# A change to a kernel

A Trainium2 kernel in raw Bass. Each change is traced through the code before it is run; then its result is given, and at the end why.

## The inputs

From the reference program:

~~~python
D_MODEL = 1024
BATCH = 1
SEQ = 512
DEPTH = 2
N_META = 16
EXPAND = 2
D_INNER = EXPAND * D_MODEL
N_A = DEPTH // 2
N_B = DEPTH - N_A
GLA_HEADS = 4
GLA_DK_TOTAL = D_INNER // 2
GLA_HEAD_K = GLA_DK_TOTAL // GLA_HEADS
GLA_HEAD_V = D_INNER // GLA_HEADS
GLA_GATE_RANK = 16
GLA_GATE_NORMALIZER = 16.0
GLA_CHUNK = 16
GLA_IN_COLS = 2 * GLA_DK_TOTAL + D_INNER + GLA_GATE_RANK + D_INNER
FOX_HEADS = 16
FOX_HEAD_DIM = D_INNER // FOX_HEADS
FOX_BLOCK = 128
FOX_IN_COLS = 2 * D_INNER
KV_COLS = 2 * D_INNER + FOX_HEADS
RMS_EPS = 1e-6
NEG_INF = -1e30
kernel_name = "gla_fox_yoco_meta_hybrid"
_drawn_inputs = setup_inputs
def setup_inputs(seed: int = 0) -> dict:
    key = jax.random.key(seed)
    ks = jax.random.split(key, 16)
    f32 = jnp.float32
    nrm = lambda k, shape, scale: jax.random.normal(k, shape, f32) * scale
    return {
        "x": nrm(ks[0], (BATCH, SEQ, D_MODEL), 1.0),
        "meta_tokens": nrm(ks[1], (N_META, D_MODEL), 1.0),
        "norm_g": 1.0 + nrm(ks[2], (DEPTH, D_MODEL), 0.02),
        "gla_w_in": nrm(ks[3], (N_A, D_MODEL, GLA_IN_COLS), D_MODEL ** -0.5),
        "gla_w_gate_up": nrm(ks[4], (N_A, GLA_GATE_RANK, GLA_DK_TOTAL), GLA_GATE_RANK ** -0.5),
        "gla_b_gate": nrm(ks[5], (N_A, GLA_DK_TOTAL), 0.02),
        "gla_head_norm_g": 1.0 + nrm(ks[6], (N_A, GLA_HEAD_V), 0.02),
        "gla_w_out": nrm(ks[7], (N_A, D_INNER, D_MODEL), 0.5 * D_INNER ** -0.5),
        "kv_norm_g": 1.0 + nrm(ks[8], (D_MODEL,), 0.02),
        "fox_w_kv": nrm(ks[9], (D_MODEL, KV_COLS), D_MODEL ** -0.5),
        "fox_b_forget": nrm(ks[10], (FOX_HEADS,), 0.02),
        "fox_w_in": nrm(ks[11], (N_B, D_MODEL, FOX_IN_COLS), D_MODEL ** -0.5),
        "fox_w_out": nrm(ks[12], (N_B, D_INNER, D_MODEL), 0.5 * D_INNER ** -0.5),
        "final_norm_g": 1.0 + nrm(ks[13], (D_MODEL,), 0.02),
    }
def setup_inputs(seed=0):
    import zlib
    import numpy as np
    out = dict(_drawn_inputs(seed))
    spreads = {}
    factors = {'norm_g': 4.274,
     'gla_b_gate': 8.0,
     'gla_head_norm_g': 8.0,
     'kv_norm_g': 8.0,
     'fox_b_forget': 8.0,
     'final_norm_g': 2.746}
    for name, (base, spread) in spreads.items():
        noise = np.random.default_rng([zlib.crc32(name.encode()), seed]).standard_normal(out[name].shape)
        drawn = base * np.exp(spread * noise) if base else spread * noise
        out[name] = __import__('jax').numpy.asarray(drawn.astype(out[name].dtype))
    for name, factor in factors.items():
        out[name] = (out[name] * factor).astype(out[name].dtype)
    return out
~~~

## The kernel

This version passes the check below. Parts that the changes do not touch are left out, as marked.

~~~python
import concourse.bass as bass
from concourse import mybir
from contextlib import ExitStack
F32 = mybir.dt.float32
F32R = mybir.dt.float32r
I32 = mybir.dt.int32
ALU = mybir.AluOpType
ACT = mybir.ActivationFunctionType
AX = mybir.AxisListType
P = 128
D_MODEL = 1024
D_INNER = 2 * D_MODEL
# ... lines 13 to 15 left out
HALF = T // 2
KT = D_MODEL // P
# ... lines 18 to 20 left out
CH = 1024
GLA_HEADS = 4
GLA_DK, GLA_DV = D_INNER // 2 // GLA_HEADS, D_INNER // GLA_HEADS
CT, VT = GLA_DK // P, GLA_DV // P
# ... lines 25 to 29 left out
YT = D_INNER // P
EPS = 1e-6
LO_RING, HI_RING = 6, 4
# ... lines 33 to 62 left out
S0, NS = 2, 15
# ... lines 64 to 68 left out
FIRST_STRIPS = ["Q00", "Q01", "K00", "K01", "V00", "R00", "V01", "R01", "V02", "R02", "V03", "R03"]
GP = [(x, h) for h in range(1, GLA_HEADS) for x in "qkvrws"]
GP_STRIPS = {"q": ("Q", 0, 1), "k": ("K", 0, 1), "v": ("V", 1, 0), "r": ("R", 1, 0), "w": ("V", 3, 2), "s": ("R", 3, 2)}
GP_BANK = {1: 2, 6: 2, 7: 2, 2: 3, 5: 0, 3: 0, 4: 1}
GP_ORDER = []
for _n in range(len(GP)):
    GP_ORDER += [(1, _n)] + ([(3, _n - 1)] if _n else []) + [(p, _n) for p in (2, 6, 5, 7, 4)]
GP_ORDER += [(3, len(GP) - 1)]
GP_AT = {x: i + 1 for i, x in enumerate(GP_ORDER)}
T_AT = {0: 1, 2: 2, 1: 3, 3: 4}
GP_OUT, GP_OUT_W = ("11", "22", "21", "12"), ("22", "21", "11", "12")
def pair(x, h):
    return GP.index((x, h))
# ... lines 82 to 88 stand in the diff
                "V02", "G10", "G11", "R02", "X01", "A00", "V03", "A01", "X02", "R03", "A02", "X03"]
    first = [f"A{h - 1}3", f"X{h}0"]
    gates = [f"G{h + 1}{t}" for t in range(CT)] if h + 1 < GLA_HEADS else []
    return (first + gates + [f"X{h}1", f"A{h}0", f"A{h}1", f"X{h}2", f"A{h}2", f"X{h}3"]
            + ([f"A{h}3"] if h + 1 == GLA_HEADS else []))
def strassen(h):
    return S0 <= h < NS
# ... lines 96 to 131 left out
    elif _job[0] in "XG" or _job in ("K00", "LOWF"):
# ... lines 133 to 149 left out
CHUNKS = (FIRST_STRIPS + [c for n in range(len(GP)) for c in pair_chunks(n)] + [f"W{d}{half}" for d in range(KT) for half in "ab"]
# ... lines 151 to 153 left out
CHUNK = {c: n for n, c in enumerate(CHUNKS)}
def loaded(c):
    return c[0] != "e" and not (c[0] == "s" and c[2] in "456") and not (c[0] == "p" and c[3] == "e")
LOADED = [c for c in CHUNKS if loaded(c)]
AT = {c: n for n, c in enumerate(LOADED)}
LOADS = [sum(loaded(CHUNKS[m]) for m in range(n % LO_RING, n + 1, LO_RING)) for n in range(len(CHUNKS))]
# ... lines 160 to 177 left out
def program(nc, xT, consts, vecs, w_low, w_up, w_all, w_f, out, rows_out):
    with ExitStack() as c:
        def sb(name, shape, dt=F32, on=c):
            return on.enter_context(nc.sbuf_tensor(name, shape, dt))
        def sem(name):
            return c.enter_context(nc.semaphore(name))
# ... lines 184 to 195 left out
        with ExitStack() as one:
            y = sb("y", [P, YT, T], F32, one)
            raw = sb("raw", [P, LO_RING, CH], F32, one)
        y_lo = sb("y_lo", [P, YT, T], F32R)
        w_lo = sb("w_lo", [P, LO_RING, CH], F32R)
        w_hi = sb("w_hi", [P, HI_RING, CH], F32R)
# ... lines 202 to 206 left out
        with ExitStack() as one:
            rstd = sb("rstd", [P, T], F32, one)
        rstd_lo = sb("rstd_lo", [P, T], F32R)
# ... lines 210 to 213 left out
        th = sb("th", [P, 3, KT // 2, HALF], F32R)
# ... lines 215 to 218 left out
        with ExitStack() as one:
# ... lines 220 to 227 left out
            s2 = sb("s2", [P, CT, T], F32, one)
# ... lines 229 to 292 left out
        g_stack = y_lo[0:R_ALL, 12, :]
        up_stack = y_lo[0:R_ALL, 13:15, :].rearrange("p a n -> p (a n)")[:, 0:D_INNER // 2]
# ... lines 295 to 299 left out
        GP_X = {1: (part_of(xh, 0, 0), part_of(xl, 0, 0)), 2: (part_of(xh, 1, 0), part_of(xl, 1, 0)), 3: (part_of(xh, 1, 1), part_of(xl, 1, 1)),
                5: (th[:, 0], part_of(tl, 0, 0)), 6: (th[:, 1], part_of(tl, 0, 1)), 7: (th[:, 2], part_of(tl, 1, 0)),
                4: (part_of(xh, 0, 1), part_of(tl, 1, 1))}
        def four(ap):
            return ap.rearrange("p (k n) -> p k n", n=P)
# ... lines 305 to 313 stand in the diff
        def pair_to(n):
            x, h = GP[n]
# ... lines 316 to 371 left out
        h_loaded = [sem(f"h_loaded{k}") for k in range(KT)]
        w_loaded = [sem(f"w_loaded{n}") for n in range(LO_RING)]
        ones_loaded = sem("ones_loaded")
        first_loaded, set_hi, half_lo = (sem(n) for n in ("first_loaded", "set_hi", "half_lo"))
        vec_loaded, low_loaded, cst_loaded, up_loaded, f_loaded, stored = (
            sem(n) for n in ("vec_loaded", "low_loaded", "cst_loaded", "up_loaded", "f_loaded", "stored"))
        hi_made, lo_made = sem("hi_made"), sem("lo_made")
        job_done, half_done, sums_done, score_done, rtok_done, prob_done = (
            sem(n) for n in ("job_done", "half_done", "sums_done", "score_done", "rtok_done", "prob_done"))
        xh_made, xl_made, squared, added, rooted, rstd_made, rtok_made = (
            sem(n) for n in ("xh_made", "xl_made", "squared", "added", "rooted", "rstd_made", "rtok_made"))
        low_made, zeroed, stack_zeroed, g_stack_zeroed, glow_copied, glow_summed, glow_hi, glow_lo, up_lo, up_stacked = (
# ... lines 384 to 390 stand in the diff
        masked, ghi_made, glo_made, hsq_made, hacc_made, y_made, yn_made, yhi_made, ylo_made = (
            sem(n) for n in ("masked", "ghi_made", "glo_made", "hsq_made", "hacc_made", "y_made", "yn_made", "yhi_made", "ylo_made"))
        h_made, zh_made, zl_made, x2g_made, x2_normed, x2h_made, x2l_made = (
            sem(n) for n in ("h_made", "zh_made", "zl_made", "x2g_made", "x2_normed", "x2h_made", "x2l_made"))
        t_made, thi_made, tlo_made, sum_made, s1hi_made, s1lo_made, prod_done = (
            sem(n) for n in ("t_made", "thi_made", "tlo_made", "sum_made", "s1hi_made", "s1lo_made", "prod_done"))
        copied, out_made, y_kept, y_back = (sem(n) for n in ("copied", "out_made", "y_kept", "y_back"))
        sq_made, acc_made = sem("sq_made"), sem("acc_made")
        sum_hi, sum_lo = sem("sum_hi"), sem("sum_lo")
        norm_spread, diag_made = sem("norm_spread"), sem("diag_made")
        tail_summed, tail_rooted, tail_root, tail_diag, tail_spread, tail_turned, row_act, row_dve, stored_act = (
            sem(n) for n in ("tail_summed", "tail_rooted", "tail_root", "tail_diag", "tail_spread", "tail_turned", "row_act", "row_dve", "stored_act"))
        f_copied, f_sum, f_logit, f_act, cum_done, cum_made, sums_kept, sub_made, pads = (
            sem(n) for n in ("f_copied", "f_sum", "f_logit", "f_act", "cum_done",
                             "cum_made", "sums_kept", "sub_made", "pads"))
        sub_loaded = [sem(f"sub_loaded{b}") for b in range(NBLK)]
        kf_made, khi_made, klo_made, qhi_made, qlo_made, biased = (
            sem(n) for n in ("kf_made", "khi_made", "klo_made", "qhi_made", "qlo_made", "biased"))
        fvhi_made, fvlo_made, fsilu_made = (
            sem(n) for n in ("fvhi_made", "fvlo_made", "fsilu_made"))
        u_used, z_end_made, end_copied, end_sum, end_hi, end_lo, h_kept = (
            sem(n) for n in ("u_used", "z_end_made", "end_copied", "end_sum", "end_hi", "end_lo", "h_kept"))
        max_made, prob_made, inv_made, prob_scaled, ahi_made, alo_made, fy_made, zhi_made, zlo_made = (
            sem(n) for n in ("max_made", "prob_made", "inv_made", "prob_scaled", "ahi_made", "alo_made", "fy_made", "zhi_made", "zlo_made"))
        o_made, scaled, final_made, tail_done = (
            sem(n) for n in ("o_made", "scaled", "final_made", "tail_done"))
# ... lines 417 to 458 left out
        def wait_chunk_used(eng, n):
            name = CHUNKS[n]
            if name[0] == "p":
                eng.wait_ge(prod_done, GP_AT[({"a": 2, "e": 3, "b": 4}[name[3]], int(name[1:3]))])
            elif name[0] == "u":
                g, part = int(name[1]), int(name[2])
                if part < VH - 1:
                    eng.wait_ge(u_used, (VH - 1) * g + part + 1)
                else:
                    eng.wait_ge(job_done, JOB[f"u{g}"] + 1)
            elif name[0] in "rqe" and strassen(int(name[1:])):
                eng.wait_ge(prod_done, made(int(name[1:]), {"r": 2, "e": 3, "q": 4}[name[0]]))
            elif name[0] == "s":
                eng.wait_ge(prod_done, tail_made(int(name[1]), ("n1", "n", "m1", "m", "5", "6", "3")[int(name[2])]))
            elif name[0] not in "Ww":
                eng.wait_ge(job_done, JOB[name] + 1)
            elif name[2] == "b":
                eng.wait_ge(job_done, JOB[name[0:2]] + 1)
            else:
                eng.wait_ge(half_done, int(name[1]) + 1 if name[0] == "W" else KT + 1 + min(int(name[1]), 3))
# ... lines 479 to 482 left out
        def _(sp):
            def load(n):
                if n >= LO_RING:
                    wait_chunk_used(sp, n - LO_RING)
                sp.dma_start(raw[:, n % LO_RING, :], w_all[AT[CHUNKS[n]]]).then_inc(w_loaded[n % LO_RING], 16)
            for k in range(KT):
                sp.dma_start(hT[:, k, :], xT[:, k, :]).then_inc(h_loaded[k], 16)
                if k == 0:
                    sp.dma_start(raw[:, 0, 0:CH // 2], w_all[0, :, 0:CH // 2]).then_inc(first_loaded, 16)
                if k == 2:
                    sp.dma_start(raw[:, 0, CH // 2:CH], w_all[0, :, CH // 2:CH]).then_inc(w_loaded[0], 16)
            load(1)
            sp.dma_start(ones, consts[:, C_ONES:C_ALL]).then_inc(ones_loaded, 16)
            load(2)
            sp.dma_start(cst[:, 0:C_ONES], consts[:, 0:C_ONES]).then_inc(cst_loaded, 16)
            load(3)
            sp.dma_start(f_raw[:], w_f).then_inc(f_loaded, 16)
            sp.wait_ge(set_hi, 2)
            sp.wait_ge(g_stack_zeroed, 1)
            for r in (R_HI, R_MID):
# ... lines 503 to 522 stand in the diff
                else:
                    sp.wait_ge(g_cum, CT * GLA_HEADS + 1)
# ... lines 525 to 536 left out
            for n in range(4, len(CHUNKS)):
                if n in spread:
                    spread_sums(spread[n])
                if n == CHUNK["W2b"]:
                    sp.wait_ge(prod_done, len(GP_ORDER))
# ... lines 542 to 555 left out
                if n == back:
                    sp.wait_ge(prod_done, made(NS - 1, PRODUCTS[-1]))
# ... lines 558 to 560 left out
                if n == CHUNK[f"r{FOX_HEADS - 1}"] + LO_RING:
                    done(sp, f"r{FOX_HEADS - 1}")
                    sp.wait_ge(zhi_made, YT // 2 + 1)
# ... lines 564 to 570 stand in the diff
                sp.wait_ge(final_made, d // 2 + 1)
# ... lines 572 to 578 left out
        def _(pool):
            nc.gpsimd.memset(y_lo[0:R_ALL, 12:15, :].bitcast(F32), 0.0).then_inc(g_stack_zeroed, 1)
# ... lines 581 to 586 left out
            def first_weight_sums():
# ... lines 588 to 590 left out
                s2, s4 = raw[:, e % LO_RING, 0:CH // 2], raw[:, e % LO_RING, CH // 2:CH]
                for n in (r, q):
                    pool.wait_ge(w_loaded[n % LO_RING], 16 * LOADS[n])
# ... lines 594 to 597 left out
                nc.gpsimd.tensor_tensor(s2, s1_raw[:], w11, ALU.add).then_inc(sum_made, 1)
                pool.wait_ge(sum_made, 3)
                nc.gpsimd.tensor_tensor(s4, s2, w12, ALU.add).then_inc(sum_made, 1)
            def later_weight_sums(h):
                i = h - S0
                r, e = CHUNK[f"r{h}"], CHUNK[f"e{h}"]
                w11, w12 = raw[:, r % LO_RING, 0:CH // 2], raw[:, r % LO_RING, CH // 2:CH]
                s2, s4 = raw[:, e % LO_RING, 0:CH // 2], raw[:, e % LO_RING, CH // 2:CH]
                pool.wait_ge(sum_made, 4 * i + 2)
                wait_chunk_used(pool, e - LO_RING)
                nc.gpsimd.tensor_tensor(s2, s1_raw[:], w11, ALU.add).then_inc(sum_made, 1)
                pool.wait_ge(sum_made, 4 * i + 3)
# ... lines 610 to 628 stand in the diff
                if h + 1 < FOX_HEADS:
                    mask_sums(h + 1)
                if S0 < h + 2 < NS:
                    later_weight_sums(h + 2)
        @block.scalar
        def _(act):
            def split(n):
                if n >= len(CHUNKS):
                    return
                name = CHUNKS[n]
                if name[0] == "s" and name[2] in "456":
                    i = int(name[2]) - 4
                    act.wait_ge(sum_made, tail_sum(int(name[1]), (1, 3, 4)[i]))
                    wait_chunk_used(act, n - HI_RING)
                    nc.scalar.activation(w_hi[:, n % HI_RING, 0:SW], s_raw[:, i], ACT.Copy).then_inc(hi_made, 1)
                    return
                if name[0] == "s" and name[2] == "0":
# ... lines 646 to 652 stand in the diff
                            act.wait_ge(s3_sum, 16 * (int(name[1:3]) + 1))
                elif name[0] == "e":
                    act.wait_ge(sum_made, 4 * (int(name[1:]) - S0 + 1))
                else:
                    act.wait_ge(w_loaded[n % LO_RING], 16 * LOADS[n])
                    if name[0] == "q" and strassen(int(name[1:])):
# ... lines 659 to 664 stand in the diff
            hi_next = [CHUNK[f"W{KT - 1}b"] + AHEAD + 1]
            def split_to(name):
                while hi_next[0] <= CHUNK[name]:
                    split(hi_next[0])
# ... lines 669 to 681 left out
            for k in range(KT):
                act.wait_ge(h_loaded[k], 16)
                nc.scalar.activation(xh[:, k, :], hT[:, k, :], ACT.Copy, scale=vec[:, G_NORM0 + k:G_NORM0 + k + 1]).then_inc(xh_made, 1)
                if k == 0:
                    act.wait_ge(first_loaded, 16)
                    nc.scalar.activation(w_hi[:, 0, 0:CH // 2], raw[:, 0, 0:CH // 2], ACT.Copy).then_inc(set_hi, 1)
                if k == 2:
                    act.wait_ge(w_loaded[0], 16)
                    nc.scalar.activation(w_hi[:, 0, CH // 2:CH], raw[:, 0, CH // 2:CH], ACT.Copy).then_inc(hi_made, 1)
# ... lines 691 to 831 left out
            def y_high(h):
                act.wait_ge(score_done, GLA_HEADS)
# ... lines 834 to 836 left out
            def keep(n, i):
                act.wait_ge(prod_done, GP_AT[((1, 6, 7)[i], n)])
# ... lines 839 to 841 left out
            def s1_high(n):
                if n == len(GP):
                    return
                act.wait_ge(s1_sum, 16 * (n + 1))
                if n:
                    act.wait_ge(prod_done, GP_AT[(5, n - 1)])
                else:
                    done(act, "R03")
# ... lines 850 to 855 stand in the diff
                    nc.scalar.activation(part_of(xh, 0, 1), sums_raw[3], ACT.Copy).then_inc(xh_made, 1)
                else:
                    nc.scalar.activation(th[:, n], sums_raw[n], ACT.Copy).then_inc(xh_made, 1)
            def tokens_high(k, t):
                nc.scalar.activation(part_of(xh, k, t), part_of(hT, k, t), ACT.Copy).then_inc(xh_made, 1)
            for h in range(GLA_HEADS):
                if h == 0:
# ... lines 863 to 885 left out
                    gla_square(0, 0)
                    gla_values_hi(0, 1)
                    gate_log(1)
                    split(CHUNK["p00a"])
                    gla_gate(0, 2)
                    gla_square(0, 1)
                    gla_values_hi(0, 2)
                    token_sums_high(0)
# ... lines 894 to 900 stand in the diff
                    gla_square(0, 2)
# ... lines 902 to 908 left out
                    token_sums_high(3)
                    continue
                else:
# ... lines 912 to 967 stand in the diff
                if h + 1 < GLA_HEADS:
                    gate_abs(h + 1, 0)
# ... lines 970 to 976 stand in the diff
                    y_high(0)
# ... lines 978 to 987 stand in the diff
                gla_square(h, 1)
                gla_values_hi(h, 2)
                keep(n, 1)
                s1_high(n + 1)
# ... lines 992 to 998 stand in the diff
            gla_square(3, 3)
            head_sum_hi(3)
            split(CHUNK["W1a"])
            root("h3", GLA_DV)
            ahead("W0a")
            ahead("W0b")
# ... lines 1005 to 1021 left out
            def keys_hi(h):
                act.wait_ge(kf_made, h + 1)
                if h:
                    act.wait_ge(score_done, GLA_HEADS + NBLK * h)
# ... lines 1026 to 1279 left out
        def _(dve):
            def split(n):
                if n >= len(CHUNKS):
                    return
# ... lines 1284 to 1290 stand in the diff
                        wait_chunk_used(dve, n - LO_RING)
                        nc.vector.tensor_tensor(w_lo[:, n % LO_RING, 0:SW], s_raw[:, i - 4], w_hi[:, n % HI_RING, 0:SW].bitcast(F32), ALU.subtract).then_inc(lo_made, 1)
                        return
# ... lines 1294 to 1299 stand in the diff
                split(CHUNK[name] + AHEAD)
            lo_next = [CHUNK["u00"]]
            def split_to(name):
                while lo_next[0] <= CHUNK[name]:
                    split(lo_next[0])
                    lo_next[0] += 1
            def tt(out, a, b, op, made):
                nc.vector.tensor_tensor(out, a, b, op).then_inc(made, 1)
# ... lines 1308 to 1323 left out
            for k in range(KT):
                dve.wait_ge(xh_made, k + 1)
                nc.vector.scalar_tensor_tensor(xl[:, k, :], hT[:, k, :], vec[:, G_NORM0 + k:G_NORM0 + k + 1], xh[:, k, :].bitcast(F32),
                                               op0=ALU.mult, op1=ALU.subtract).then_inc(xl_made, 1)
# ... lines 1328 to 1368 left out
            def gate_logs(h):
                dve.wait_ge(g_act, 4 * h + 4)
                dve.wait_ge(g_min, 2 * h + 2)
                tt(s2[:], s2[:], s1[:], ALU.subtract, g_log)
            def gate_sum(h, t):
                dve.wait_ge(g_log, h + 1)
                nc.vector.tensor_tensor_scan(b_[:, t, :], reset, s2[:, t, :], 0.0, ALU.mult, ALU.add).then_inc(g_cum, 1)
# ... lines 1376 to 1506 left out
            def last_head_norm():
                h = GLA_HEADS - 1
# ... lines 1509 to 1512 left out
                                            ALU.mult).then_inc(yn_made, 2)
            def y_low(h):
# ... lines 1515 to 1547 stand in the diff
                if x != "a":
                    split(CHUNK[f"p{n:02d}{x}"])
                    return
                m = CHUNK[f"p{n:02d}a"]
                tt(w_lo[:, m % LO_RING, CH // 2:CH], raw[:, m % LO_RING, CH // 2:CH], w_hi[:, m % HI_RING, CH // 2:CH].bitcast(F32), ALU.subtract, lo_made)
            def pair_out(n, name):
                x, h = GP[n]
                a, b = pair_to(n)
                product, u, i = {"11": (2, u1, 0), "22": (5, u3[:], 2), "21": (4, u3[:], 2), "12": (3, u2, 1)}[name]
                dve.wait_ge(copied, 3 * n + i + 1)
                dve.wait_ge(prod_done, GP_AT[(product, n)])
# ... lines 1559 to 1569 left out
            def tokens_low(k, t, n):
                dve.wait_ge(xh_made, KT + n)
                tt(part_of(xl, k, t), part_of(hT, k, t), part_of(xh, k, t).bitcast(F32), ALU.subtract, xl_made)
            def token_sums_low(c, k, t, hi, n, used):
                dve.wait_ge(xh_made, KT + n)
                if used:
                    dve.wait_ge(xl_made, KT + used)
                dve.wait_ge(xn_made, KT + 4)
                tt(part_of(tl, k, t), sums_raw[c], hi.bitcast(F32), ALU.subtract, xl_made)
# ... lines 1579 to 1582 left out
            def token_sum(c):
                b11, b12, b21, b22 = (part_of(hT, k, t) for k in range(2) for t in range(2))
                if c == 0:
                    dve.wait_ge(xn_made, KT)
                    dve.wait_ge(glow_lo, 1)
                    dve.wait_ge(up_stacked, 16 * 3)
                    tt(sums_raw[0], b11, b12, ALU.subtract, xn_made)
                elif c == 2:
                    tt(sums_raw[2], b22, b12, ALU.subtract, xn_made)
                elif c == 1:
                    dve.wait_ge(xn_made, KT + 2)
                    nc.vector.scalar_tensor_tensor(sums_raw[1], sums_raw[2], -1.0, b11, op0=ALU.mult, op1=ALU.subtract).then_inc(xn_made, 1)
                else:
                    dve.wait_ge(xn_made, KT + 3)
                    tt(sums_raw[3], sums_raw[1], b21, ALU.add, xn_made)
# ... lines 1598 to 1602 left out
            for h in range(GLA_HEADS):
                if h == 0:
# ... lines 1605 to 1649 left out
                    gate_min(1, 0)
                    norm_tokens(KT - 1)
                    gate_min(1, 1)
                    token_sum(0)
                    gla_out(0, 0)
                    gla_values_lo(0, 1)
                    token_sum(2)
                    gla_gate(0, 2)
                    token_sum(1)
                    gla_out(0, 1)
                    gla_values_lo(0, 2)
                    head_add(0, 1)
                    token_sum(3)
                    gate_logs(1)
                    token_sums_low(1, 0, 1, th[:, 1], 3, 0)
                    first_low(0)
                    pair_low(0, "a")
                    done(dve, "R03")
                    tokens_low(0, 0, 4)
                    gla_gate(0, 3)
                    gla_out(0, 2)
                    gla_values_lo(0, 3)
                    tokens_low(1, 0, 5)
                    head_add(0, 2)
# ... lines 1674 to 1681 stand in the diff
                    else:
# ... lines 1683 to 1685 left out
                    pair_low(n, "b")
                    if h == 1:
# ... lines 1688 to 1693 stand in the diff
                    if h == 1:
                        gate_sum(h, 0)
                        gate_sum(h, 1)
                        difs_first(h)
                        difs_second(h)
                    pair_out(n, "22")
# ... lines 1700 to 1734 stand in the diff
                    mul_qc(h)
# ... lines 1736 to 1754 stand in the diff
                    gate_min(h + 1, 1)
                pair_out(n, "21")
                pair_out(n, "11")
                if h:
                    half_inverse(h - 1, 0)
                    half_inverse(h - 1, 1)
# ... lines 1761 to 1771 stand in the diff
                if h + 1 == GLA_HEADS:
                    y_low(1)
                else:
                    gate_logs(h + 1)
                    gate_sum(h + 1, 0)
# ... lines 1777 to 1780 left out
                gla_values_lo(h, 2)
# ... lines 1782 to 1787 stand in the diff
                    difs_first(h + 1)
                    difs_second(h + 1)
                pair_out(n, "22")
# ... lines 1791 to 1796 stand in the diff
            head_add(3, 2)
# ... lines 1798 to 1801 left out
            split(CHUNK["W1a"])
            inverse("h3", acc[:])
            ahead("W0a")
            ahead("W0b")
# ... lines 1806 to 1866 left out
            def weight_sums(h):
# ... lines 1868 to 1871 left out
                for n in (r, q):
                    dve.wait_ge(w_loaded[n % LO_RING], 16 * LOADS[n])
                if i:
                    dve.wait_ge(prod_done, made(h - 1, 5))
# ... lines 1876 to 1878 left out
            def first_sums(h):
                dve.wait_ge(prod_done, made(h, 6))
                dve.wait_ge(copied, 3 * len(GP) + h - S0 + 1)
# ... lines 1882 to 1886 left out
            def second_sums(h):
                dve.wait_ge(prod_done, made(h, 7))
# ... lines 1889 to 1893 left out
                dve.wait_ge(prod_done, made(h, 4))
                dve.wait_ge(out_made, output(h, "m"))
                tt(fkf[:, 0:HS], bank(2, 0, HS), fkf[:, 0:HS], ALU.add, out_made)
            def last_sum_of(h):
                dve.wait_ge(prod_done, made(h, 3))
                dve.wait_ge(out_made, output(h, "m"))
                tt(fsr(h)[:, HS:SEQ], bank(0, 0, HS), first, ALU.add, out_made)
            def sum_lo_first(h):
                dve.wait_ge(s1hi_made, len(GP) + h - S0 + 1)
                dve.wait_ge(sum_made, 4 * (h - S0) + 3)
                tt(s1_lo[:], s1_raw[:], s1_hi[:].bitcast(F32), ALU.subtract, s1lo_made)
            def end_values_first_sum(g):
                parts = end_groups(g)
# ... lines 1907 to 1925 left out
            def subtract_sums(h, b):
                n = KEYS[b]
                dve.wait_ge(score_done, GLA_HEADS + NBLK * h + max(b, 1) + 1)
# ... lines 1929 to 2293 left out
        def _(pe):
# ... lines 2295 to 2458 left out
            def gla_transposed(h, v):
# ... lines 2460 to 2463 left out
                if h + 1 == GLA_HEADS and v == 1:
                    pe.wait_ge(glo_made, 5 * h + 5)
                transposed(f"X{h}{v}", gvt2[v % 2])
            def pair_weights(n, product):
                if product == 5:
                    pe.wait_ge(s1lo_made, n + 1)
                    low = gs1(n)[1]
                    return [(gs1_hi[:, k // 2, k % 2 * P:(k % 2 + 1) * P], low[:, k * P:(k + 1) * P]) for k in range(KT // 2)]
# ... lines 2472 to 2478 stand in the diff
                hi, low = four(w_hi[:, m % HI_RING, c]), four(w_lo[:, m % LO_RING, c])
                return [(hi[:, k, :], low[:, k, :]) for k in range(KT // 2)]
            def gp(product, n):
                w = pair_weights(n, product)
                if n == 0:
                    hi, lo = {1: (4, 2), 2: (5, 3), 6: (3, 1), 5: (1, 4), 7: (2, 5), 3: (6, 6), 4: (7, 7)}[product]
                    pe.wait_ge(xh_made, KT + hi)
                    pe.wait_ge(xl_made, KT + lo)
                if product == 1:
                    if n:
                        pe.wait_ge(copied, 3 * n)
                    else:
                        pe.wait_ge(vt_made, 4)
                        pe.wait_ge(strip_made, 8)
# ... lines 2493 to 2498 left out
                elif n:
                    pe.wait_ge(out_made, gp_out_at(n - 1, {2: "11", 5: "12", 4: "21"}[product]))
# ... lines 2501 to 2728 left out
            def product(o, w, k0, x):
# ... lines 2730 to 2923 left out
        elif name[0] in "Ww":
            half_rows = name[-1] == "b"
            chunks.append(rows(wo1 if name[0] == "W" else wo2, CH * half_rows, KT, n * P, P))
        elif name[0] in "QKVRp":
# ... lines 2928 to 2976 left out
~~~

## The check

Each version is built for the chip and then run in the instruction-level simulator with its race detector on. The run must end, and the outputs must be finite and agree with the reference within bounds. A version can fail by a data race, a semaphore race, a deadlock, NaN or inf, wrong values, a read of memory that it has not written, or a refusal by the build. The simulator fills memory that was never written with NaN and refuses most reads of bytes that still belong to an earlier tile. The race detector takes semaphore waits and drains, with what follows from them, as order. Queue order serves between TensorE's matmuls and transposes, except in the row-tile case below; on another engine it does not order a compute instruction's write after an earlier compute instruction's read, whatever the distance. It also counts as data races, when nothing orders them, two engines on one PSUM bank and 32-partition quadrant, reads included; two matmuls from different row tiles of one tiling mode into one bank and quadrant; and two Pool instructions in which different Q7 cores both read or both write the same 16 partitions, the cores being counted from each operand's start partition. A wait on an engine's compute instruction covers its earlier compute instructions. Most reads of SBUF or PSUM bytes last written under another tensor's name are refused, padding included.

## Change 1, to the kernel above

~~~diff
--- before.py
+++ after.py
@@ -82,7 +82,7 @@
 def gp_out_at(n, name):
     return len(GP_OUT) * n + (GP_OUT_W if GP[n][0] == "w" else GP_OUT).index(name) + 1
 def pair_chunks(n):
-    return [f"p{n:02d}{x}" for x in "aeb"]
+    return [f"p{n:02d}{x}" for x in "abe"]
 def gla_jobs(h):
     if h == 0:
         return ["Q00", "Q01", "K00", "G00", "G01", "K01", "V00", "R00", "X00", "V01", "R01",
@@ -305,9 +305,12 @@
         gs1_hi = xl[:, 0:2, HALF:HALF + 2 * P]
         u1, u2 = x_raw[:, 2, HALF:T], x_raw[:, 3, HALF:T]
         def gs1(n):
-            if n % 2 == 0:
+            if n % 3 == 0:
                 return s1_even[:], s1_even_lo[:]
-            return rstd[:, 0:CH // 2], rstd_lo[:, 0:CH // 2]
+            if n % 3 == 1:
+                return rstd[:, 0:CH // 2], rstd_lo[:, 0:CH // 2]
+            row = 11 if GP[n][1] < GLA_HEADS - 1 else 14
+            return y[:, row, 0:CH // 2], y_lo[:, row, 0:CH // 2]
         def pair_raw(n, x):
             c = raw[:, CHUNK[f"p{n:02d}{x}"] % LO_RING, :]
             return c[:, 0:CH // 2], c[:, CH // 2:CH]
@@ -384,7 +387,8 @@
             sem(n) for n in ("low_made", "zeroed", "stack_zeroed", "g_stack_zeroed", "glow_copied", "glow_summed", "glow_hi", "glow_lo", "up_lo", "up_stacked"))
         strip_made, vt_made, silu_made, vhi_made, vlo_made = (
             sem(n) for n in ("strip_made", "vt_made", "silu_made", "vhi_made", "vlo_made"))
-        s1_loaded, s1_sum, s3_sum, s24_made = (sem(n) for n in ("s1_loaded", "s1_sum", "s3_sum", "s24_made"))
+        s1_loaded, s2_loaded, s4_loaded = (sem(n) for n in ("s1_loaded", "s2_loaded", "s4_loaded"))
+        s1_sum, s2_sum, s3_sum, s4_sum = (sem(n) for n in ("s1_sum", "s2_sum", "s3_sum", "s4_sum"))
         xn_made, whole_made = (sem(n) for n in ("xn_made", "whole_made"))
         g_act, g_min, g_log, g_cum, dif_made, exp_made, mul_made = (
             sem(n) for n in ("g_act", "g_min", "g_log", "g_cum", "dif_made", "exp_made", "mul_made"))
@@ -503,20 +507,45 @@
                 sp.dma_start(up_stack[r:r + RANK, :].bitcast(F32), up_h.bitcast(F32)).then_inc(up_stacked, 16)
             sp.wait_ge(up_lo, 1)
             sp.dma_start(up_stack[R_LO:R_LO + RANK, :].bitcast(F32), up_l.bitcast(F32)).then_inc(up_stacked, 16)
-            def load_pair(m):
-                n, x = int(CHUNKS[m][1:3]), CHUNKS[m][3]
-                if x == "a":
-                    load(m)
-                elif x == "b":
-                    if n == 1:
-                        sp.wait_ge(strip_made, 8)
-                        sp.wait_ge(xn_made, KT)
-                    elif n:
-                        sp.wait_ge(prod_done, GP_AT[(5, n - 2)])
-                    if n:
-                        sp.wait_ge(s1_sum, 16 * n)
-                    sp.dma_start(gs1(n)[0], w_all[AT[f"p{n:02d}b"], :, 0:CH // 2]).then_inc(s1_loaded, 16)
-                    load(m)
+            def load_s1(n):
+                if n == 1:
+                    sp.wait_ge(strip_made, 8)
+                    sp.wait_ge(xn_made, KT)
+                elif n == 2:
+                    sp.wait_ge(xl_made, KT + 7)
+                elif n > 2:
+                    sp.wait_ge(prod_done, GP_AT[(5, n - 3)])
+                if n:
+                    sp.wait_ge(s1_sum, 16 * n)
+                sp.dma_start(gs1(n)[0], w_all[AT[f"p{n:02d}b"], :, 0:CH // 2]).then_inc(s1_loaded, 16)
+            def load_s2(n):
+                m = CHUNK[f"p{n:02d}e"]
+                if n < 2:
+                    wait_chunk_used(sp, m - LO_RING)
+                else:
+                    sp.wait_ge(prod_done, GP_AT[(6, n - 2)])
+                if n:
+                    sp.wait_ge(s2_sum, 16 * n)
+                sp.dma_start(pair_raw(n, "e")[0], w_all[AT[f"p{n:02d}a"], :, 0:CH // 2]).then_inc(s2_loaded, 16)
+            def load_s4(n):
+                m = CHUNK[f"p{n:02d}e"]
+                wait_chunk_used(sp, m - LO_RING)
+                if n:
+                    sp.wait_ge(s4_sum, 16 * n)
+                sp.dma_start(pair_raw(n, "e")[1], w_all[AT[f"p{n:02d}a"], :, CH // 2:CH]).then_inc(s4_loaded, 16)
+            def load_pair(n):
+                load(CHUNK[f"p{n:02d}a"])
+                load_s2(n)
+                if n == 0:
+                    load_s1(0)
+                elif n == 1:
+                    load_s1(1)
+                elif n + 1 < len(GP):
+                    load_s1(n + 1)
+                load(CHUNK[f"p{n:02d}b"])
+                load_s4(n)
+                if n == 1:
+                    load_s1(2)
             def spread_sums(h):
                 if h:
                     sp.wait_ge(biased, NBLK * h)
@@ -564,7 +593,8 @@
                     for r in range(2 * QR):
                         sp.dma_start(yr[:, r, :], y_keep[r]).then_inc(y_back, 16)
                 if CHUNKS[n][0] == "p":
-                    load_pair(n)
+                    if CHUNKS[n][3] == "a":
+                        load_pair(int(CHUNKS[n][1:3]))
                 elif loaded(CHUNKS[n]):
                     load(n)
             for d in range(0, KT, 2):
@@ -610,19 +640,36 @@
                 nc.gpsimd.tensor_tensor(s4, s2, w12, ALU.add).then_inc(sum_made, 1)
             def ptt(out, a, b, op, made):
                 nc.gpsimd.tensor_tensor(out, a, b, op).then_inc(made, 1)
-            def pair_sums(n):
+            def first_sum(n):
+                pool.wait_ge(s1_loaded, 16 * (n + 1))
+                pool.dma_start(gs1(n)[0], w_all[AT[f"p{n:02d}b"], :, CH // 2:CH], accum_op=ALU.add).then_inc(s1_sum, 16)
+            def second_sum(n):
+                pool.wait_ge(s2_loaded, 16 * (n + 1))
+                pool.wait_ge(s1_sum, 16 * (n + 1))
+                pool.dma_start(pair_raw(n, "e")[0], gs1(n)[0], accum_op=ALU.add).then_inc(s2_sum, 16)
+            def third_sum(n):
                 b = CHUNK[f"p{n:02d}b"]
-                from_a, from_b = (w_all[AT[f"p{n:02d}{x}"]] for x in "ab")
-                s1_ = gs1(n)[0]
-                s3 = raw[:, b % LO_RING, 0:CH // 2]
-                pool.wait_ge(s1_loaded, 16 * (n + 1))
-                pool.dma_start(s1_, from_b[:, CH // 2:CH], accum_op=ALU.add).then_inc(s1_sum, 16)
                 pool.wait_ge(w_loaded[b % LO_RING], 16 * LOADS[b])
                 if n:
                     pool.wait_ge(s3_sum, 16 * n)
-                pool.dma_start(s3, from_a[:, 0:CH // 2], accum_op=ALU.add).then_inc(s3_sum, 16)
-            for n in range(len(GP)):
-                pair_sums(n)
+                pool.dma_start(pair_raw(n, "b")[0], w_all[AT[f"p{n:02d}a"], :, 0:CH // 2], accum_op=ALU.add).then_inc(s3_sum, 16)
+            def fourth_sum(n):
+                pool.wait_ge(s4_loaded, 16 * (n + 1))
+                pool.wait_ge(s2_sum, 16 * (n + 1))
+                pool.dma_start(pair_raw(n, "e")[1], pair_raw(n, "e")[0], accum_op=ALU.add).then_inc(s4_sum, 16)
+            first_sum(0)
+            second_sum(0)
+            third_sum(0)
+            fourth_sum(0)
+            first_sum(1)
+            for n in range(1, len(GP)):
+                second_sum(n)
+                if n > 1 and n + 1 < len(GP):
+                    first_sum(n + 1)
+                third_sum(n)
+                fourth_sum(n)
+                if n == 1:
+                    first_sum(2)
             mask_sums(0)
             first_weight_sums()
             for h in range(FOX_HEADS):
@@ -646,7 +693,7 @@
                     act.wait_ge(sum_made, tail_sum(int(name[1]), 2))
                 if name[0] == "p":
                     if name[3] == "e":
-                        act.wait_ge(s24_made, 2 * (int(name[1:3]) + 1))
+                        act.wait_ge(s4_sum, 16 * (int(name[1:3]) + 1))
                     else:
                         act.wait_ge(w_loaded[n % LO_RING], 16 * LOADS[n])
                         if name[3] == "b":
@@ -659,6 +706,9 @@
                         act.wait_ge(sum_made, 4 * (int(name[1:]) - S0) + 2)
                 if n >= HI_RING:
                     wait_chunk_used(act, n - HI_RING)
+                if name[0] == "p" and name[3] == "e":
+                    nc.scalar.activation(w_hi[:, n % HI_RING, CH // 2:CH], raw[:, n % LO_RING, CH // 2:CH], ACT.Copy).then_inc(hi_made, 1)
+                    return
                 nc.scalar.activation(w_hi[:, n % HI_RING, :], raw[:, n % LO_RING, :], ACT.Copy).then_inc(hi_made, 1)
             def ahead(name):
                 split(CHUNK[name] + AHEAD)
@@ -850,6 +900,11 @@
                 nc.scalar.activation(gs1_hi, two(gs1(n)[0]), ACT.Copy).then_inc(s1hi_made, 1)
             def pair_high(n, x):
                 split(CHUNK[f"p{n:02d}{x}"] if n < len(GP) else CHUNK["W0a" if x == "a" else "W0b"])
+            def second_high(n):
+                m = CHUNK[f"p{n:02d}e"]
+                act.wait_ge(s2_sum, 16 * (n + 1))
+                wait_chunk_used(act, m - HI_RING)
+                nc.scalar.activation(w_hi[:, m % HI_RING, 0:CH // 2], raw[:, m % LO_RING, 0:CH // 2], ACT.Copy).then_inc(s1hi_made, 1)
             def token_sums_high(n):
                 act.wait_ge(xn_made, KT + T_AT[n])
                 if n == 3:
@@ -894,7 +949,7 @@
                     token_sums_high(2)
                     token_sums_high(1)
                     gla_value(0, 3)
-                    pair_high(0, "e")
+                    second_high(0)
                     act.wait_ge(xn_made, KT)
                     done(act, "R03")
                     tokens_high(0, 0)
@@ -912,56 +967,63 @@
                     n = pair("q", h)
                     if h > 1:
                         gla_gate(h - 1, 2)
+                    if h > 1:
+                        second_high(n)
                     keep(n, 0)
                     pair_high(n, "b")
                     if h > 1:
                         gla_gate(h - 1, 3)
                     keep(n, 1)
+                    pair_high(n, "e")
                     pair_high(n + 1, "a")
                     gla_square(h - 1, 3)
                     s1_high(n + 1)
                     head_sum_hi(h - 1)
                     keep(n, 2)
                     decay_qd(h)
-                    pair_high(n + 1, "e")
                     decay_kd(h)
                     n = pair("k", h)
+                    second_high(n)
                     keep(n, 0)
                     pair_high(n, "b")
                     decay_32(h)
                     keep(n, 1)
+                    pair_high(n, "e")
                     pair_high(n + 1, "a")
                     s1_high(n + 1)
                     decay_64(h)
                     keep(n, 2)
-                    pair_high(n + 1, "e")
                     n = pair("v", h)
+                    second_high(n)
                     keep(n, 0)
                     pair_high(n, "b")
                     decay_kb(h)
                     decay_qb(h)
                     keep(n, 1)
+                    pair_high(n, "e")
                     pair_high(n + 1, "a")
                     s1_high(n + 1)
                     decays_last(h)
                     keep(n, 2)
-                    pair_high(n + 1, "e")
                     root(f"h{h - 1}", GLA_DV)
                     n = pair("r", h)
+                    second_high(n)
                     keep(n, 0)
                     pair_high(n, "b")
                     keep(n, 1)
+                    pair_high(n, "e")
                     pair_high(n + 1, "a")
                     s1_high(n + 1)
                     gla_values_hi(h, 0)
                     keep(n, 2)
-                    pair_high(n + 1, "e")
                     gla_gate(h, 0)
                 n = pair("w", h)
+                second_high(n)
                 keep(n, 0)
                 gla_scores_hi(h)
                 gla_gate(h, 1)
                 pair_high(n, "b")
+                pair_high(n, "e")
                 pair_high(n + 1, "a")
                 keep(n, 1)
                 s1_high(n + 1)
@@ -970,7 +1032,6 @@
                 keep(n, 2)
                 if h + 1 < GLA_HEADS:
                     gate_abs(h + 1, 1)
-                pair_high(n + 1, "e")
                 if h + 1 < GLA_HEADS:
                     gate_exp(h + 1)
                 else:
@@ -978,10 +1039,12 @@
                 n = pair("s", h)
                 gla_square(h, 0)
                 gla_values_hi(h, 1)
+                second_high(n)
                 keep(n, 0)
                 if h + 1 < GLA_HEADS:
                     gate_log(h + 1)
                 pair_high(n, "b")
+                pair_high(n, "e")
                 pair_high(n + 1, "a")
                 if h + 1 == GLA_HEADS:
                     y_high(1)
@@ -992,7 +1055,6 @@
                 gla_square(h, 2)
                 keep(n, 2)
                 gla_values_hi(h, 3)
-                pair_high(n + 1, "e")
             gla_gate(3, 2)
             gla_gate(3, 3)
             y_high(2)
@@ -1284,7 +1346,7 @@
                 name = CHUNKS[n]
                 dve.wait_ge(hi_made, n + 1)
                 if name[0] == "p":
-                    dve.wait_ge(*((s3_sum, 16 * (int(name[1:3]) + 1)) if name[3] == "b" else (s24_made, 2 * (int(name[1:3]) + 1))))
+                    dve.wait_ge(*((s3_sum, 16 * (int(name[1:3]) + 1)) if name[3] == "b" else (s4_sum, 16 * (int(name[1:3]) + 1))))
                 if name[0] == "s":
                     p, i = int(name[1]), int(name[2])
                     if i > 3:
@@ -1294,6 +1356,9 @@
                     dve.wait_ge(sum_made, tail_sum(p, (2, 1, 3, 4)[i]))
                 if name[0] == "r" and strassen(int(name[1:])):
                     dve.wait_ge(sum_made, 4 * (int(name[1:]) - S0 + 1))
+                if name[0] == "p" and name[3] == "e":
+                    tt(w_lo[:, n % LO_RING, CH // 2:CH], raw[:, n % LO_RING, CH // 2:CH], w_hi[:, n % HI_RING, CH // 2:CH].bitcast(F32), ALU.subtract, lo_made)
+                    return
                 nc.vector.tensor_tensor(w_lo[:, n % LO_RING, :], raw[:, n % LO_RING, :], w_hi[:, n % HI_RING, :].bitcast(F32),
                                         ALU.subtract).then_inc(lo_made, 1)
             def ahead(name):
@@ -1515,33 +1580,25 @@
                 for i in range(4 * h, 4 * h + 4):
                     dve.wait_ge(yhi_made, i + 1)
                     tt(y_lo[:, i, :], y[:, i, :], y_hi[:, i, :].bitcast(F32), ALU.subtract, ylo_made)
-            def second_sum(n):
-                m = CHUNK[f"p{n:02d}e"]
-                wait_chunk_used(dve, m - LO_RING)
-                dve.wait_ge(w_loaded[(m - 1) % LO_RING], 16 * LOADS[m - 1])
-                dve.wait_ge(s1_sum, 16 * (n + 1))
-                tt(pair_raw(n, "e")[0], gs1(n)[0], pair_raw(n, "a")[0], ALU.add, s24_made)
-            def fourth_sum(n):
-                dve.wait_ge(s24_made, 2 * n + 1)
-                s2, s4 = pair_raw(n, "e")
-                tt(s4, s2, pair_raw(n, "a")[1], ALU.add, s24_made)
             def first_low(n):
                 if n == len(GP):
                     split(CHUNK["W0a"])
                     return
-                second_sum(n)
-                fourth_sum(n)
                 dve.wait_ge(hi_made, CHUNK[f"p{n:02d}a"] + 1)
-                dve.wait_ge(s24_made, 2 * n + 2)
                 m = CHUNK[f"p{n:02d}a"]
                 tt(w_lo[:, m % LO_RING, 0:CH // 2], raw[:, m % LO_RING, 0:CH // 2], w_hi[:, m % HI_RING, 0:CH // 2].bitcast(F32), ALU.subtract, half_lo)
             def s1_low(n):
                 if n == len(GP):
                     return
-                dve.wait_ge(s1hi_made, n + 1)
-                dve.wait_ge(s24_made, 2 * n + 1)
+                dve.wait_ge(s1hi_made, 2 * n + (1 if n else 2))
+                dve.wait_ge(s2_sum, 16 * (n + 1))
                 raw_, low = gs1(n)
                 tt(two(low), two(raw_), gs1_hi.bitcast(F32), ALU.subtract, s1lo_made)
+            def second_low(n):
+                dve.wait_ge(s1hi_made, 2 * n + (2 if n else 1))
+                dve.wait_ge(s4_sum, 16 * (n + 1))
+                m = CHUNK[f"p{n:02d}e"]
+                tt(w_lo[:, m % LO_RING, 0:CH // 2], raw[:, m % LO_RING, 0:CH // 2], w_hi[:, m % HI_RING, 0:CH // 2].bitcast(F32), ALU.subtract, half_lo)
             def pair_low(n, x):
                 if n == len(GP):
                     return
@@ -1674,8 +1731,9 @@
                     continue
                 else:
                     n = pair("q", h)
-                    pair_low(n, "e")
-                    s1_low(n)
+                    second_low(n)
+                    if h == 1:
+                        s1_low(n)
                     if h == 1:
                         token_sums_low(0, 0, 0, th[:, 0], 1, 2)
                         token_sums_low(2, 1, 0, th[:, 2], 2, 3)
@@ -1688,6 +1746,7 @@
                         tokens_low(1, 1, 6)
                         token_sums_low(3, 1, 1, part_of(xh, 0, 1), 7, 6)
                     pair_out(n, "11")
+                    pair_low(n, "e")
                     first_low(n + 1)
                     gla_out(h - 1, 3)
                     head_add(h - 1, 3)
@@ -1700,35 +1759,37 @@
                     pair_out(n, "21")
                     head_sum_lo(h - 1)
                     pair_low(n + 1, "a")
-                    pair_low(n + 1, "e")
                     s1_low(n + 1)
                     n = pair("k", h)
+                    second_low(n)
                     pair_out(n - 1, "12")
                     pair_low(n, "b")
                     pair_out(n, "11")
                     difs_third(h)
                     mul_qd(h)
                     mul_q32(h)
+                    pair_low(n, "e")
                     first_low(n + 1)
                     pair_out(n, "22")
                     pair_out(n, "21")
                     pair_low(n + 1, "a")
-                    pair_low(n + 1, "e")
                     s1_low(n + 1)
                     difs_last(h)
                     n = pair("v", h)
+                    second_low(n)
                     pair_out(n - 1, "12")
                     pair_low(n, "b")
                     pair_out(n, "11")
                     mul_q64(h)
+                    pair_low(n, "e")
                     first_low(n + 1)
                     pair_out(n, "22")
                     pair_out(n, "21")
                     pair_low(n + 1, "a")
-                    pair_low(n + 1, "e")
                     s1_low(n + 1)
                     mul_qj(h)
                     n = pair("r", h)
+                    second_low(n)
                     pair_out(n - 1, "12")
                     pair_low(n, "b")
                     pair_out(n, "11")
@@ -1736,19 +1797,21 @@
                     gla_values_lo(h, 0)
                     muls_far(h)
                     muls_k(h)
+                    pair_low(n, "e")
                     first_low(n + 1)
                     pair_out(n, "22")
                     pair_out(n, "21")
                     pair_low(n + 1, "a")
-                    pair_low(n + 1, "e")
                     s1_low(n + 1)
                 n = pair("w", h)
+                second_low(n)
                 gla_mask(h)
                 pair_out(n - 1, "12")
                 gla_scores_lo(h)
                 pair_low(n, "b")
                 if h + 1 < GLA_HEADS:
                     gate_min(h + 1, 0)
+                pair_low(n, "e")
                 first_low(n + 1)
                 pair_out(n, "22")
                 if h + 1 < GLA_HEADS:
@@ -1761,11 +1824,11 @@
                     head_row(h - 1, 0)
                     head_row(h - 1, 1)
                 pair_low(n + 1, "a")
-                pair_low(n + 1, "e")
                 s1_low(n + 1)
                 if h + 1 == GLA_HEADS:
                     y_low(0)
                 n = pair("s", h)
+                second_low(n)
                 gla_out(h, 0)
                 gla_values_lo(h, 1)
                 pair_out(n - 1, "12")
@@ -1782,6 +1845,7 @@
                 head_add(h, 1)
                 pair_out(n, "11")
                 pair_low(n, "b")
+                pair_low(n, "e")
                 first_low(n + 1)
                 if h + 1 < GLA_HEADS:
                     gate_sum(h + 1, 1)
@@ -1791,6 +1855,7 @@
                 pair_out(n, "21")
                 gla_values_lo(h, 3)
                 pair_low(n + 1, "a")
+                s1_low(n + 1)
             split(CHUNK["W0b"])
             pair_out(len(GP) - 1, "12")
             gla_out(3, 2)
@@ -2472,7 +2537,9 @@
                 x, half = {1: ("a", 0), 2: ("a", 1), 6: ("e", 0), 3: ("e", 1), 7: ("b", 0), 4: ("b", 1)}[product]
                 m = CHUNK[f"p{n:02d}{x}"]
                 if product == 1:
-                    pe.wait_ge(half_lo, n + 2)
+                    pe.wait_ge(half_lo, 2 * n + 2)
+                elif product == 6:
+                    pe.wait_ge(half_lo, 2 * n + 3)
                 else:
                     pe.wait_ge(lo_made, m + 1)
                 c = slice(half * CH // 2, (half + 1) * CH // 2)
~~~

### Trace

1. Hunks in order.
- `pair_chunks`: chunk order per pair becomes a, b, e.
- `gs1`: S1 gets three homes, `s1_even`, `rstd`, and `y` row 11 or 14.
- Semaphores: `s24_made` goes; `s2_loaded`, `s4_loaded`, `s2_sum`, `s4_sum` come.
- SP: `load_s1`, `load_s2`, `load_s4`, and a new `load_pair(n)`, called on "a".
- Pool: four accumulating DMAs per pair, reordered.
- ACT `split`: "e" waits on `s4_sum` and converts only the second half; `second_high` converts the first half and increments `s1hi_made`.
- ACT loop: `second_high(n)` and `pair_high(n, "e")` added; every `pair_high(n + 1, "e")` removed.
- DVE: "e" split halved; the engine sums removed; `second_low` added on `half_lo`; `s1_low` and `pair_low(·, "e")` moved.
- PE: product 1 waits `half_lo` 2n+2, product 6 waits 2n+3.

2. Chunk numbers. `FIRST_STRIPS` holds 12, so pair n has a = 12+3n, b = 13+3n, e = 14+3n. The last, n = 17, has 63, 64, 65. Then W0a = 66, W0b = 67, W1a = 68. Raw slots modulo 6: a in 0/3, b in 1/4, e in 2/5. High slots modulo 4: a(n) replaces e(n-1), b(n) replaces a(n-1), e(n) replaces b(n-1).

3. High-ring waits. a(n+1) waits for product (3, n), which would follow (1, n+1). Is that a cycle? Chunk 15+3n minus 4 is 11+3n, which is e(n-1), so the wait is really (3, n-1); it sits right after (1, n). In step 2, a(n) therefore replaces e(n-2), as 12+3n-4 = 8+3n = 14+3(n-2). Likewise b(n) replaces 9+3n = a(n-1), and e(n) replaces 10+3n = b(n-1). `second_high(n)` waits (4, n-1), the last reader of b(n-1). No cycle.

4. Sums. S1 = b0 + b1, S2 = S1 + a0, S3 = b0 + a0 in the first half of b, S4 = S2 + a1 in the second half of e. `second_sum` waits `s2_loaded` and `s1_sum` at 16(n+1); `fourth_sum` waits `s4_loaded` and `s2_sum`. The Trainium skill's DMA page says only a full completion count means the data has landed; each accumulate waits for that. In-place lows: `s1_low` waits `s2_sum`, and `second_low` waits `s4_sum`, so neither overwrites a source still being read. Closed.

5. SP against Pool. Pool issues first, second, third, fourth for 0, then first(1); for 1: second, third, fourth, then first(2); for 2: second(2), first(3), third, fourth; for 17 no further first. SP: pair 1 loads a, S2, S1(1), b, S4, S1(2); pair 2 loads a, S2(2), S1(3), b, S4. Each Pool wait is met by a load that does not wait on a later Pool item. `load_s4(n)` needs (3, n-2), after (1, n-1), available from pair n-1. Closed.

6. S1 in `y`. Row 11 serves n = 2, 5, 8, 11. Its real owner, `gla_out(2, 3)`, runs in h = 3 after `pair_out(12, "11")`, which waits for (2, 12), past (5, 11). Row 14 serves n = 14 and 17; it overlaps `up_stack`, whose last users are G30 and G31. `load_s1(14)` waits for (5, 11). ACT calls `gate_abs(3, 1)` before `second_high(11)`, and (6, 11), ahead of (5, 11), needs that. The body of `gate_abs` is left out, so this rests on its name. `load_s1(2)` waits `xl_made` at KT+7; row 11's earlier user is in left-out lines.

7. Counts of `half_lo`. One increment precedes; `first_low(0)` makes 2, `second_low(0)` 3, `first_low(1)` 4, `second_low(1)` 5, up to `second_low(17)` 37. PE waits 2n+2 and 2n+3: agreement.

8. Counts of `s1hi_made`. `second_low(0)` waits 1 and `s1_low(0)` waits 2; from n = 1, S1 gives 2n+1 and S2 gives 2n+2. The pairs now total 36. But `sum_lo_first` still has `dve.wait_ge(s1hi_made, len(GP) + h - S0 + 1)`, which is 19 for h = 2 and 31 for h = 14. Both are already met, so this wait no longer holds DVE for ACT's `s1_hi`. Another covering wait could be in left-out lines. This is a possible data race, in the later attention phase.

9. Count of `hi_made`. DVE's `split` waits `hi_made` at n+1, so ACT must convert every chunk in order. ACT's sequence at the pairs' end: in "s" of h = 3, n = 17, `pair_high(n, "b")` (64), `pair_high(n, "e")` (65), `pair_high(n + 1, "a")`. The last has n = 18, and `pair_high` maps it to W0a (66). `hi_made` is then 67.

10. Who converts W0b? `pair_high` reaches W0b only through `else "W0b"` with n = 18 and x other than "a". The old call was `pair_high(n + 1, "e")` after `gla_values_hi(h, 3)`; the change deletes it. The new `pair_high(n, "e")` has n at most 17. After the loop ACT prints `gla_gate(3, 2)`, `gla_gate(3, 3)`, `y_high(2)`, `gla_square(3, 3)`, `head_sum_hi(3)`, `split(CHUNK["W1a"])`. These lines and the tail of "s" are all visible; W0b is not among them.

11. DVE's side. After the loop: `split(CHUNK["W0b"])`, then `pair_out(len(GP) - 1, "12")`, `gla_out(3, 2)`, and later `head_add(3, 2)`. The split waits `hi_made` at 68. ACT has 67; its next increment is `split(CHUNK["W1a"])`.

12. Can ACT reach that? Before it come `gla_square(h, 2)` for h = 3, `gla_square(3, 3)` and `head_sum_hi(3)`. They need head 3's outputs, made by `gla_out(3, 2)` and what follows, all behind the stopped split on DVE. The bodies of `gla_square` and `head_sum_hi` are left out, but the square of an output and the head's sum cannot precede the output. DVE waits for ACT's 68th conversion, and ACT waits for DVE's `gla_out`.

13. If ACT somehow passed, is the count repaired? W1a would stand in for W0b, with stale `w_hi` slot 3, and each later chunk would be one increment behind; the last wait at n+1 could never be met. A hang remains.

14. Weighing. The missing W0b conversion is certain on every schedule and is met as GLA's pairs end, before the attention phase where the unchanged `s1hi_made` threshold could give a race. The forecast is a deadlock: DVE at `hi_made` 68, ACT waiting for head 3's output.

Verdict before the run: it deadlocks (chance of passing: 2 in 100).

### Result

The version deadlocked.

~~~text
DeadlockException: Deadlock detected!
simulate(): machine quiescent with 11 timeline(s) still parked — deadlock:
  Core 0: ACT waits for DVE, DVE waits for ACT.
  Core 0: ACT is stuck at I-2049 (Activation, kernel.py:853): out_made (Sem194) is 71 and must be >= 72. DVE I-4297 (TensorTensor, kernel.py:1372) would add 1, but comes 2 instructions after I-4293, where DVE is stuck; 96 more instructions would add to it.
  Core 0: DVE is stuck at I-4293 (TensorTensor, kernel.py:1362): hi_made (Sem124) is 67 and must be >= 68. ACT I-2066 (Activation, kernel.py:712) would add 1, but comes 10 instructions after I-2049, where ACT is stuck; 112 more instructions would add to it.
  Core 0: PL is stuck at I-901 (TensorTensor, kernel.py:616): sub_loaded0 (Sem221) is 0 and must be >= 16. SP I-395 (DMACopy, kernel.py:558) would add 16, but comes 27 instructions after I-341, where SP is stuck; 15 more instructions would add to it.
  Core 0: PE is stuck at I-9706 (EventSemaphore, just before kernel.py:2472): y_made (Sem175) is 14 and must be >= 15. 
~~~

## Trying a fix

Step 10 names it: the change dropped ACT's only W0b conversion. DVE's `hi_made` 67 against 68 is step 11's split; ACT's `out_made` 71 against 72 awaits `pair_out(len(GP) - 1, "12")` behind it. Restore that conversion before `gla_gate(3, 2)`, and mend step 8's `s1hi_made` threshold.

~~~diff
--- before.py
+++ after.py
@@ -1056,4 +1056,5 @@
                 keep(n, 2)
                 gla_values_hi(h, 3)
+            split(CHUNK["W0b"])
             gla_gate(3, 2)
             gla_gate(3, 3)
@@ -1965,5 +1966,5 @@
                 tt(fsr(h)[:, HS:SEQ], bank(0, 0, HS), first, ALU.add, out_made)
             def sum_lo_first(h):
-                dve.wait_ge(s1hi_made, len(GP) + h - S0 + 1)
+                dve.wait_ge(s1hi_made, 2 * len(GP) + h - S0 + 1)
                 dve.wait_ge(sum_made, 4 * (h - S0) + 3)
                 tt(s1_lo[:], s1_raw[:], s1_hi[:].bitcast(F32), ALU.subtract, s1lo_made)
~~~

ACT converts chunk 67 where it did before the change; its high slot needs only (2, 17), so `hi_made` reaches 68 and DVE goes on to `pair_out`. The pairs leave `s1hi_made` at 36, and the new threshold counts from there. Left-out lines with another `s1hi_made` threshold, or a race in the attention phase that the deadlock hid, remain the risk. Chance of passing: 84 in 100.

The patched version passed the check.

The run confirms that ACT and DVE now get past chunk 67, and that the whole program agrees with the reference with no race reported; a chip was not tried. The patch cures the fault and gives up no part of the change. The new `s1hi_made` threshold passed along with it but was not tested alone, so the run does not show that 19 to 31 would have raced. The printed lines show no other stale threshold.

## Why change 1 failed

The rule comes from the code: DVE's `split` waits for `hi_made` at n + 1, so ACT has to convert the chunks without a gap. Before the change, the last `pair_high(n + 1, "e")` ran past the pairs' end and supplied W0b, ahead of `gla_gate(3, 2)`. By the code, the circular wait does not depend on the checker, so a chip would hang as well (not run).

The trace in hindsight. Step 10 decided it, with the counts of steps 9 and 11. Step 12 is false in "They need head 3's outputs, made by `gla_out(3, 2)`" and in "ACT waits for DVE's `gla_out`": ACT waited for the last block of pair 17, which `pair_out` adds ahead of `gla_out(3, 2)`. Step 14 repeats it in "ACT waiting for head 3's output". Step 12 rested on left-out bodies; in the kernel before the change, `gla_square(3, 2)` already stood ahead of the W0b conversion that DVE awaits before `gla_out(3, 2)`, so it cannot need that call. Step 2's "a(n) replaces e(n-1)" is false, as step 3 found: 8+3n is e(n-2). Step 6 rested on the name `gate_abs`. Step 8's recount holds: 19 and 31 against 36 increments. The patched version removes that fault with `2 * len(GP)`; whether it raced was not run, the deadlock coming first.

To carry over. When calls that serve item n+1 are replaced by calls that serve item n, check what the last old call did past the end of the list, and recount every later threshold on a semaphore whose number of increments changes.
